# A change to a kernel

A Trainium2 kernel in raw Bass. Each change is traced through the code before it is run; then its result is given, and at the end why.

## The inputs

From the reference program:

~~~python
D_MODEL = 1024
BATCH = 1
SEQ = 1024
DEPTH = 1
DEC_BATCH = 8
DEC_SEQ = 4
PAST_LEN = 8192
PAGE_SIZE = 128
D_A = D_MODEL // 2
H_A = 4
DK = D_A // H_A
DV = D_A // H_A
D_B = D_MODEL - D_A
POOL_WINDOWS = (2, 4, 8, 16)
POOL_GROUP = D_B // len(POOL_WINDOWS)
POOL_HIST = max(POOL_WINDOWS) - 1
D_MIX = D_A + D_B
D_IN = 4 * D_A + D_B
CHUNK = 64
N_EXPERTS = 32
TOP_K = 4
D_FF = 1024
SWIGLU_LIMIT = 7.0
SWIGLU_ALPHA = 1.702
EPS = 1e-6
kernel_name = "hymba_hgrn2_pool_moe_adaln_step"
_drawn_inputs = setup_inputs
def setup_inputs(seed: int = 0) -> dict:
    key = jax.random.key(seed)
    ks = jax.random.split(key, 24)
    f32 = jnp.float32
    nrm = lambda k, shp, s: jax.random.normal(k, shp, f32) * s
    return {
        "x_prompt": nrm(ks[0], (BATCH, SEQ, D_MODEL), 1.0),
        "x_sample": nrm(ks[1], (DEC_BATCH, DEC_SEQ, D_MODEL), 1.0),
        "state_hgrn": nrm(ks[2], (DEPTH, DEC_BATCH, H_A, DK, DV), 0.5),
        "state_pool": nrm(ks[3], (DEPTH, DEC_BATCH, POOL_HIST, D_B), 1.0),
        "c_prompt": nrm(ks[4], (BATCH, D_MODEL), 1.0),
        "c_sample": nrm(ks[5], (DEC_BATCH, D_MODEL), 1.0),
        "w_ada": nrm(ks[6], (DEPTH, D_MODEL, 6 * D_MODEL), 0.5 * D_MODEL ** -0.5),
        "b_ada": nrm(ks[7], (DEPTH, 6 * D_MODEL), 0.02),
        "norm1": 1.0 + nrm(ks[8], (DEPTH, D_MODEL), 0.02),
        "norm2": 1.0 + nrm(ks[9], (DEPTH, D_MODEL), 0.02),
        "w_in": nrm(ks[10], (DEPTH, D_MODEL, D_IN), D_MODEL ** -0.5),
        "lower_bounds": nrm(ks[11], (DEPTH + 1, D_A), 0.5),
        "hgrn_norm": 1.0 + nrm(ks[12], (DEPTH, H_A, DV), 0.02),
        "w_pool": nrm(ks[13], (DEPTH, len(POOL_WINDOWS), POOL_GROUP, POOL_GROUP), POOL_GROUP ** -0.5),
        "pool_scale": 1.0 + nrm(ks[14], (DEPTH, D_B), 0.1),
        "w_out": nrm(ks[15], (DEPTH, D_MIX, D_MODEL), D_MIX ** -0.5),
        "w_router": nrm(ks[16], (DEPTH, D_MODEL, N_EXPERTS), D_MODEL ** -0.5),
        "b_router": nrm(ks[17], (DEPTH, N_EXPERTS), 0.01),
        "w_gu": nrm(ks[18], (DEPTH, N_EXPERTS, D_MODEL, 2 * D_FF), D_MODEL ** -0.5),
        "b_gu": nrm(ks[19], (DEPTH, N_EXPERTS, 2 * D_FF), 0.02),
        "w_down": nrm(ks[20], (DEPTH, N_EXPERTS, D_FF, D_MODEL), D_FF ** -0.5),
        "b_down": nrm(ks[21], (DEPTH, N_EXPERTS, D_MODEL), 0.02),
        "final_norm": 1.0 + nrm(ks[22], (D_MODEL,), 0.02),
    }
def setup_inputs(seed=0):
    import zlib
    import numpy as np
    out = dict(_drawn_inputs(seed))
    spreads = {}
    factors = {'norm1': 3.156,
     'norm2': 3.0,
     'hgrn_norm': 5.531,
     'b_router': 20.056,
     'b_gu': 8.0,
     'b_down': 42.403,
     'final_norm': 7.897}
    for name, (base, spread) in spreads.items():
        noise = np.random.default_rng([zlib.crc32(name.encode()), seed]).standard_normal(out[name].shape)
        drawn = base * np.exp(spread * noise) if base else spread * noise
        out[name] = __import__('jax').numpy.asarray(drawn.astype(out[name].dtype))
    for name, factor in factors.items():
        out[name] = (out[name] * factor).astype(out[name].dtype)
    return out
~~~

## The kernel

This version passes the check below. Parts that the changes do not touch are left out, as marked.

~~~python
from contextlib import ExitStack
import concourse.bass as bass
from concourse import mybir
F32 = mybir.dt.float32
F32R = mybir.dt.float32r
I32 = mybir.dt.int32
U32 = mybir.dt.uint32
ALU = mybir.AluOpType
ACT = mybir.ActivationFunctionType
AX = mybir.AxisListType.X
P = 128
D = 1024
# ... lines 13 to 18 left out
NTOK = 1024
NB, TS = 8, 4
NS = NB * TS
TILES = NTOK // P
# ... lines 23 to 26 left out
E = 32
TOPK = 4
# ... lines 29 to 39 left out
BLOCKS = (1, 2, 4, 8, 16, 32, 64)
# ... lines 41 to 51 left out
def modulation(nc, a, scratch):
# ... lines 53 to 55 left out
    with ExitStack() as ctx:
        def sb(name, shape, dt=F32):
            return ctx.enter_context(nc.sbuf_tensor(name, shape, dt))
# ... lines 59 to 71 left out
        def _(sp):
            sp.dma_start(c9[0:1, :], a["c_prompt"]).then_inc(s["c_in"], 16)
            sp.dma_start(c9[1:NC, :], a["c_sample"]).then_inc(s["c_in"], 16)
            with sp.Fori(0, NP // BUF) as i:
                for j in range(BUF):
# ... lines 77 to 80 left out
                    sp.dma_start(bada[j][:, :], a["b_ada"][0:1, cols].broadcast_to([NC, 512])).then_inc(s[f"b_in{j}"], 16)
        @block.gpsimd
        def _(pool):
# ... lines 84 to 88 left out
            pool.iota(blank[:, :, 1], [[1, SLOTS // P]], base=NT * TOPK, channel_multiplier=SLOTS // P).then_inc(s["blank"], 1)
            pool.wait_ge(s["blank"], 1)
            pool.dma_start(scratch["slots"].rearrange("(p n) c -> p n c", p=P), blank[:, :, :]).then_inc(s["list_out"], 16)
            pool.wait_ge(s["list_out"], 16)
        @block.tensor
        def _(pe):
            for j in range(BUF):
                pe.sem_inc(s[f"w_free{j}"], 1)
# ... lines 97 to 111 left out
        def _(act):
            act.wait_ge(s["c_in"], 32)
            act.activation(sig[:, :], c9[:, :], ACT.Sigmoid).then_inc(s["c_sig"], 1)
            with act.Fori(0, NP // BUF) as i:
                for j in range(BUF):
                    act.wait_ge(s[f"mod{j}"], i + 1)
                    act.dma_start(scratch["mod"][:, bass.ds((i * BUF + j) * 512, 512)], modt[j][:, :]).then_inc(s[f"mod_out{j}"], 16)
# ... lines 119 to 121 left out
        def _(dve):
            for j in range(BUF):
                dve.sem_inc(s[f"mod_free{j}"], 1)
                dve.sem_inc(s[f"mod_out{j}"], 16)
# ... lines 126 to 129 left out
            with dve.Fori(0, NP // BUF) as i:
                for j in range(BUF):
# ... lines 132 to 134 left out
                    dve.tensor_tensor(modt[j][:, :], pm[j][0:NC, :], bada[j][:, :], ALU.add).then_inc(s[f"mod{j}"], 1)
                    dve.engine_nop().then_inc(s[f"mod_free{j}"], 1)
    s.clear()
def mixing(nc, a, scratch, out, keep):
    s = Signals(nc, "mix")
    with ExitStack() as ctx:
        def sb(name, shape, dt=F32):
            return ctx.enter_context(nc.sbuf_tensor(name, shape, dt))
        probs, pdense = keep["probs"], keep["pdense"]
# ... lines 144 to 150 left out
        b_rt = sb("b_rt", [P, E])
# ... lines 152 to 157 left out
        ones = sb("ones", [P, P])
        tri = sb("tri", [P, P])
# ... lines 160 to 163 left out
        iota_e = sb("iota_e", [P, E])
        iota_i = sb("iota_i", [P, E], I32)
        entries = sb("entries", [P, TILES + 1, TOPK, 2], I32)
        slot0 = sb("slot0", [P, E])
# ... lines 168 to 176 left out
        S = sb("S", [P, HW])
# ... lines 178 to 186 left out
        lg = sb("lg", [P, E])
        top = sb("top", [P, 8])
        topi = sb("topi", [P, 8], U32)
        topf = sb("topf", [P, 8])
        sm = sb("sm", [P, 16])
        hot = sb("hot", [P, TOPK * E])
        hotp = sb("hotp", [P, TOPK * E])
        chosen = sb("chosen", [P, E])
        pos = sb("pos", [P, E])
        slotf = sb("slotf", [P, TOPK])
        slotc = sb("slotc", [P, TOPK], I32)
        entry = sb("entry", [P, TOPK, 2], I32)
# ... lines 199 to 206 left out
        pA, pB, pQ, pF, pV, pI, pG, pW = (ctx.enter_context(nc.psum_tensor(n, [P, 512], F32))
# ... lines 208 to 223 left out
        def _(sp):
            sp.dma_start(small[0:2 * H, :], a["lower_bounds"].rearrange("r (h p) -> (r h) p", p=P)).then_inc(s["small_in"], 16)
            sp.dma_start(small[2 * H:3 * H, :], a["pool_scale"].rearrange("o (h p) -> (o h) p", p=P)).then_inc(s["small_in"], 16)
            sp.dma_start(x[:, :], a["norm1"].broadcast_to([P, D])).then_inc(s["rows_in"], 16)
            sp.dma_start(h[:, :], a["norm2"].broadcast_to([P, D])).then_inc(s["rows_in"], 16)
            for dst, m in adds:
                sp.dma_start(dst[:, :], mod[0:1, m * D:(m + 1) * D].broadcast_to([P, D])).then_inc(s["rows_in"], 16)
            sp.dma_start(hnorm[:, :], a["hgrn_norm"].rearrange("o h p -> o (h p)").broadcast_to([P, HW])).then_inc(s["rows_in"], 16)
            sp.dma_start(b_rt[:, :], a["b_router"].broadcast_to([P, E])).then_inc(s["rows_in"], 16)
# ... lines 233 to 241 left out
            def store(t):
                sp.wait_ge(s["x1"], t + 1)
                sp.dma_start(scratch["x1"][bass.ds(t * P, P), :], x[:, :]).then_inc(s["x1_out"], 16)
                sp.wait_ge(s["h2"], t + 1)
                sp.dma_start(scratch["h2"][bass.ds(t * P, P), :], h[:, :]).then_inc(s["h2_out"], 16)
                sp.wait_ge(s["x1_out"], t * 16 + 16)
                sp.sem_inc(s["met"], 1)
            with sp.Fori(0, TILES - 1) as t:
                store(t)
                sp.dma_start(x[:, :], a["x_prompt"][0, bass.ds(t * P + P, P), :]).then_inc(s["x_in"], 16)
            store(TILES - 1)
            sp.wait_ge(s["S"], TILES + 1)
            sp.dma_start(out["S_p"][0, 0].rearrange("h k v -> k h v"), S[:, :].rearrange("p (h v) -> p h v", h=H)).then_inc(s["st_out"], 16)
            sp.wait_ge(s["h2_out"], 16 * (TILES + 1))
            sp.wait_ge(s["h2T_ps"], TILES)
            sp.dma_start(x[0:NS, :], a["norm1"].broadcast_to([NS, D])).then_inc(s["rows_s"], 16)
            sp.dma_start(h[0:NS, :], a["norm2"].broadcast_to([NS, D])).then_inc(s["rows_s"], 16)
            for dst, m in adds:
                for j in range(NB):
                    sp.dma_start(dst[j * TS:(j + 1) * TS, :], mod[1 + j:2 + j, m * D:(m + 1) * D].broadcast_to([TS, D])).then_inc(s["rows_s"], 16)
            sp.wait_ge(s["rows_s_set"], 1)
            sp.dma_start(x[0:NS, :], a["x_sample"].rearrange("b t d -> (b t) d")).then_inc(s["x_in"], 16)
            sp.wait_ge(s["g_mm"], TILES + 1)
# ... lines 265 to 267 left out
            sp.wait_ge(s["x1"], TILES + 1)
            sp.dma_start(scratch["x1"][NTOK:NT, :], x[0:NS, :]).then_inc(s["x1_out"], 16)
            sp.wait_ge(s["h2"], TILES + 1)
            sp.dma_start(scratch["h2"][NTOK:NT, :], h[0:NS, :]).then_inc(s["h2_out"], 16)
# ... lines 272 to 274 left out
            sp.dma_start(scratch["table"], tab_f[:, :]).then_inc(s["tab_out"], 16)
            sp.wait_ge(s["tab_out"], 16)
# ... lines 277 to 282 stand in the diff
                pe.wait_ge(s["w_pool"], 16)
                pe.wait_ge(s["pool_d"], done)
                for m in range(H):
                    last = pe.matmul(pV[:, m * T:(m + 1) * T], w_pool[:, m, :], pw1[:, m * T:(m + 1) * T], start=True, stop=True)
                last.then_inc(s["pool_mm"], 1)
            pe.wait_ge(s["h1"], done)
            for kt in range(KT):
                bank = (pA, pB)[kt // 4]
# ... lines 291 to 294 left out
            for bank, first, name in ((pF, HW, "f_mm"), (pQ, 0, "q_mm"), (pV, 4 * HW, "v_mm")):
                pe.wait_ge(s[f"w_in{first // HW}"], 16)
                for m in range(H):
                    for kt in range(KT):
# ... lines 299 to 304 stand in the diff
                    last = pe.matmul(bank[0:T, :], hT[:, kt * T:(kt + 1) * T], w_in[:, kt, first:first + HW],
                                     start=(kt == 0), stop=(kt == KT - 1))
                last.then_inc(s[name], 1)
            if sample:
                pe.wait_ge(s["hist_in"], 16)
                for m in range(H):
                    last = pe.transpose(pB[:, m * NB * HIST:(m + 1) * NB * HIST], hist[:, m * P:(m + 1) * P], ident[0:NB * HIST, 0:NB * HIST])
                last.then_inc(s["hist_ps"], 1)
                pe.wait_ge(s["vtc"], 1)
                for m in range(H):
                    last = pe.transpose(pA[0:NS, m * P:(m + 1) * P], vtc[:, m * NS:(m + 1) * NS], ident[:, :])
# ... lines 316 to 353 left out
            else:
                pe.wait_ge(s["Qz"], 1)
                pe.wait_ge(s["s0_in"], 16)
                for m in range(H):
                    for j in range(NB):
                        pe.matmul(pI[0:T, m * P:(m + 1) * P], Qz[:, (m * NB + j) * NS:(m * NB + j + 1) * NS], S0[:, j, m, :],
                                  start=(j == 0), stop=False)
                    last = pe.matmul(pI[0:T, m * P:(m + 1) * P], A[0:T, m * T:(m + 1) * T], v[0:T, m * P:(m + 1) * P], start=False, stop=True)
# ... lines 362 to 381 left out
            for n, bank in enumerate((pW, pQ)):
                for kt in range(KT):
                    last = pe.matmul(bank[0:T, :], mixT[:, kt * T:(kt + 1) * T], w_out[:, kt, n * 512:(n + 1) * 512],
                                     start=(kt == 0), stop=(kt == KT - 1))
                last.then_inc(s["out_mm"], 1)
            pe.wait_ge(s["h2"], done)
            for kt in range(KT):
                bank = (pA, pB)[kt // 4]
                last = pe.transpose(bank[:, (kt % 4) * T:(kt % 4 + 1) * T], h[0:T, kt * P:(kt + 1) * P], ident[0:T, 0:T])
            last.then_inc(s["h2T_ps"], 1)
            pe.wait_ge(s["h2T_lo"], done)
            pe.wait_ge(s["h2T_hi"], done)
            pe.wait_ge(s["w_rt"], 16)
# ... lines 395 to 403 stand in the diff
            pe.wait_ge(s["consts"], 1)
# ... lines 405 to 423 stand in the diff
            def decays():
                act.wait_ge(s["f"], done)
                act.activation(lf[:, 0:n], f[:, 0:n], ACT.Ln).then_inc(s["lf"], 1)
                act.wait_ge(s["b"], done)
                act.activation(eb[:, 0:n], b[:, 0:n], ACT.Exp).then_inc(s["eb"], 1)
                act.wait_ge(s["dk"], done)
                act.activation(dk[:, 0:n], dk[:, 0:n], ACT.Exp).then_inc(s["ek"], 1)
            def gates():
                act.wait_ge(s["g_mm"], done)
                act.activation(gs[0:T, :], pG[0:T, :], ACT.Sigmoid).then_inc(s["sgg"], 1)
            act.wait_ge(s["x_in"], 16 * done if isinstance(t, int) else t * 16 + 16)
# ... lines 435 to 440 stand in the diff
            act.activation(sgq[:, 0:n], pQ[:, 0:n], ACT.Sigmoid).then_inc(s["sgq"], 1)
            if not sample:
                decays()
            act.wait_ge(s["v_mm"], done)
            if not sample:
                act.wait_ge(s["carried"], done)
                act.activation(vx[:, :, HIST:HIST + T], pV[:, 0:n].rearrange("p (h t) -> p h t", h=H), ACT.Copy).then_inc(s["vx"], 1)
            act.wait_ge(s["i_mm"], done)
            act.activation(v[0:T, :], pI[0:T, :], ACT.Copy).then_inc(s["v"], 1)
            if sample:
                gates()
                act.activation(vtc, pV[:, 0:n], ACT.Copy).then_inc(s["vtc"], 1)
                act.activation(vxs[:, :, :, HIST:HIST + TS], pV[:, 0:n].rearrange("p (h b t) -> p h b t", h=H, b=NB), ACT.Copy)
                act.wait_ge(s["hist_ps"], 1)
                act.activation(vxs[:, :, :, 0:HIST], pB[:, 0:H * NB * HIST].rearrange("p (h b t) -> p h b t", h=H, b=NB), ACT.Copy).then_inc(s["vx"], 1)
                act.wait_ge(s["vrow_s_ps"], 1)
                act.activation(junk[0:NS, 0:HW], pA[0:NS, :], ACT.Copy).then_inc(s["vrow_s"], 1)
# ... lines 458 to 464 left out
            for i in range(len(blocks)):
                act.wait_ge(s["dlev"], level + i + 1)
                act.activation(lev[i % 2][:, 0:n], lev[i % 2][:, 0:n], ACT.Exp).then_inc(s["elev"], 1)
# ... lines 468 to 472 left out
            for m in range(H):
                last = act.activation(junk[0:T, m * P:(m + 1) * P], pI[0:T, m * P:(m + 1) * P], ACT.Square,
                                      accum_out=ss[0:T, 2 + m:3 + m])
            last.then_inc(s["sso"], 1)
            act.wait_ge(s["sso"], done)
            act.activation(rs[0:T, 2:2 + H], ss[0:T, 2:2 + H], ACT.Sqrt, scale=1.0 / P, bias=eps[0:T, :]).then_inc(s["rooto"], 1)
            act.wait_ge(s["oT_ps"], done)
            act.activation(mixT[:, 0:n], pA[:, 0:n], ACT.Copy).then_inc(s["oT"], 1)
            act.wait_ge(s["x1"], done)
# ... lines 482 to 495 stand in the diff
            act.wait_ge(s["vrow"], 1)
# ... lines 497 to 508 stand in the diff
            def gates():
# ... lines 510 to 515 left out
            dve.scalar_tensor_tensor(out=h[0:T, :], in0=x[0:T, :], scalar=rs[0:T, 0:1], in1=mul1[0:T, :], op0=ALU.mult, op1=ALU.mult).then_inc(s["h0"], 1)
            dve.wait_ge(s["h0"], done)
# ... lines 518 to 523 stand in the diff
            last.then_inc(s["f"], 1)
            dve.wait_ge(s["sgq"], done)
# ... lines 526 to 528 left out
            dve.tensor_tensor_scan(b[:, 0:n], rmask[:, 0:n], lf[:, 0:n], 0.0, ALU.mult, ALU.add).then_inc(s["b"], 1)
            dve.wait_ge(s["b"], done)
            bg = b[:, 0:n].rearrange("p (g c) -> p g c", c=G)
            dve.tensor_tensor(dk[:, 0:n].rearrange("p (g c) -> p g c", c=G), bg[:, :, G - 1:G].broadcast_to([P, n // G, G]), bg, ALU.subtract).then_inc(s["dk"], 1)
# ... lines 533 to 535 left out
            def take(i):
# ... lines 537 to 539 left out
                dve.sem_inc(s["met"], 1)
                mask = ident if i == 0 else masks[i - 1]
                dve.copy_predicated(A[0:T, 0:n].rearrange("p (h t) -> p h t", h=H),
                                    mask[0:T, 0:T].bitcast(I32).unsqueeze(1).broadcast_to([T, H, T]),
                                    (pQ if i == 0 else lvl_ps[i % 2])[0:T, 0:n].rearrange("p (h t) -> p h t", h=H)).then_inc(s["lvl"], 1)
            for i, B in enumerate(blocks):
# ... lines 546 to 549 left out
                dve.tensor_tensor(dl, border.broadcast_to(list(left.shape)), left, ALU.subtract)
                dve.tensor_tensor(dr, right, border.broadcast_to(list(left.shape)), ALU.subtract).then_inc(s["dlev"], 1)
# ... lines 552 to 557 left out
            if not sample:
                gates()
                dve.wait_ge(s["S_mm"], done)
                for m in range(H):
                    last = dve.scalar_tensor_tensor(out=S[:, m * P:(m + 1) * P], in0=S[:, m * P:(m + 1) * P], scalar=eb[:, (m + 1) * T - 1:(m + 1) * T],
                                                    in1=pG[:, m * P:(m + 1) * P], op0=ALU.mult, op1=ALU.add)
# ... lines 564 to 567 left out
            for m in range(H):
                last = dve.scalar_tensor_tensor(out=o[0:T, m * P:(m + 1) * P], in0=pI[0:T, m * P:(m + 1) * P], scalar=rs[0:T, 2 + m:3 + m],
# ... lines 570 to 572 left out
            for m in range(H):
                last = dve.tensor_scalar(mixT[:, n + m * T:n + (m + 1) * T], pV[:, m * T:(m + 1) * T], cols[:, 2 * H + m:2 * H + m + 1], None, ALU.mult)
            last.then_inc(s["pool_y"], 1)
            if sample:
                for j in range(NB):
                    dve.wait_ge(s["S_s_mm"], j + 1)
                    bank = (pG, pF)[j % 2]
                    for m in range(H):
                        c = m * NS + j * TS + TS - 1
                        dve.scalar_tensor_tensor(out=S0[:, j, m, :], in0=S0[:, j, m, :], scalar=eb[:, c:c + 1],
                                                 in1=bank[:, m * P:(m + 1) * P], op0=ALU.mult, op1=ALU.add).then_inc(s["S_s"], 1)
# ... lines 584 to 588 left out
            dve.tensor_tensor(x[0:T, :], x[0:T, :], h[0:T, :], ALU.add).then_inc(s["x1"], 1)
            dve_norm(dve, T, 1, 1, "2", done)
            dve.wait_ge(s["r2"], done)
            dve.scalar_tensor_tensor(out=h[0:T, :], in0=x[0:T, :], scalar=rs[0:T, 1:2], in1=mul2[0:T, :], op0=ALU.mult, op1=ALU.mult).then_inc(s["h20"], 1)
            dve.wait_ge(s["h20"], done)
# ... lines 594 to 641 stand in the diff
            dve.sem_inc(s["slotc_free"], 1)
            dve.wait_ge(s["cnt"], 1)
            dve.reciprocal(icnt[:, :, :], icnt[:, :, :]).then_inc(s["icnt_r"], 1)
# ... lines 645 to 652 left out
            dve.tensor_scalar(oml[:, :], lb[:, :], -1.0, 1.0, ALU.mult, ALU.add)
            dve.wait_ge(s["rows_in"], 16 * 9)
            dve.scalar_tensor_tensor(out=mul1[:, :], in0=mul1[:, :], scalar=1.0, in1=x[:, :], op0=ALU.add, op1=ALU.mult)
# ... lines 656 to 662 stand in the diff
            dve.scalar_tensor_tensor(out=mul2[0:NS, :], in0=mul2[0:NS, :], scalar=1.0, in1=h[0:NS, :], op0=ALU.add, op1=ALU.mult).then_inc(s["rows_s_set"], 1)
# ... lines 664 to 669 stand in the diff
            dve.wait_ge(s["slotc"], TILES + 1)
            dve.tensor_tensor(cnt[:, :], slot0[:, :], region0[:, :], ALU.subtract).then_inc(s["im0"], 1)
# ... lines 672 to 674 left out
            for c in range(1, REGION // ITEM):
# ... lines 676 to 678 left out
                dve.tensor_tensor(im["m"][:, :], im["m"][:, :], im["t"][:, :], ALU.add).then_inc(s["im0"], 1)
                step += 1
                dve.wait_ge(s["im0"], step)
            dve.tensor_tensor_scan(im["cum"][:, :], ones[:, 0:E], im["m"][:, :], 0.0, ALU.mult, ALU.add).then_inc(s["im1"], 1)
# ... lines 683 to 685 left out
            dve.tensor_reduce(ic[0:M, 0:1], im["le"][0:M, :], AX, ALU.add)
            dve.tensor_tensor(im["lem"][0:M, :], im["le"][0:M, :], im["m"][0:M, :], ALU.mult).then_inc(s["im1"], 1)
            dve.wait_ge(s["im1"], 3)
            dve.tensor_reduce(ic[0:M, 1:2], im["lem"][0:M, :], AX, ALU.add)
            dve.tensor_scalar(im["hot"][0:M, :], iota_e[0:M, :], ic[0:M, 0:1], None, ALU.is_equal).then_inc(s["im1"], 1)
            dve.wait_ge(s["im1"], 4)
            dve.tensor_tensor(ic[0:M, 2:3], iota_p[0:M, 0:1], ic[0:M, 1:2], ALU.subtract)
            dve.tensor_tensor(im["hot"][0:M, :], im["hot"][0:M, :], cnt[0:M, :], ALU.mult).then_inc(s["im1"], 1)
            dve.wait_ge(s["im1"], 5)
            dve.tensor_reduce(ic[0:M, 3:4], im["hot"][0:M, :], AX, ALU.add)
# ... lines 696 to 699 left out
            dve.scalar_tensor_tensor(out=ic[0:M, 6:7], in0=ic[0:M, 0:1], scalar=float(REGION), in1=ic[0:M, 4:5], op0=ALU.mult, op1=ALU.add)
            dve.tensor_scalar(ic[0:M, 7:8], ic[0:M, 0:1], float(E), float(IDLE), ALU.is_equal, ALU.mult)
            dve.tensor_scalar(ic[0:M, 8:9], ic[0:M, 5:6], float(SIZES[0]), None, ALU.is_gt).then_inc(s["im1"], 1)
            step = 8
            for size in SIZES[1:-1]:
                dve.wait_ge(s["im1"], step)
                dve.tensor_tensor(ic[0:M, 7:8], ic[0:M, 7:8], ic[0:M, 8:9], ALU.add).then_inc(s["im1"], 1)
# ... lines 707 to 710 left out
            dve.tensor_tensor(ic[0:M, 7:8], ic[0:M, 7:8], ic[0:M, 8:9], ALU.add).then_inc(s["im1"], 1)
            dve.wait_ge(s["im1"], step + 1)
# ... lines 713 to 721 stand in the diff
            pool.wait_ge(s["q"], done)
            pool.wait_ge(s["eb"], done)
# ... lines 724 to 737 left out
            src = vxs if sample else vx[:, :, :].unsqueeze(2)
# ... lines 739 to 742 left out
            for g, w in enumerate(WINDOWS):
# ... lines 744 to 749 left out
                pool.tensor_tensor(dst, c[:, :, :, sh:width], c[:, :, :, 0:nw], ALU.add).then_inc(s["win"], 1)
# ... lines 751 to 758 left out
            if not sample:
                pool.wait_ge(s["pool_d"], done)
                pool.sem_inc(s["met"], 1)
# ... lines 762 to 767 left out
            if sample:
# ... lines 769 to 775 left out
                last.then_inc(s["Qz"], 1)
                pool.wait_ge(s["v"], done)
# ... lines 778 to 790 stand in the diff
            pool.memset(ones[:, :], 1.0)
            pool.memset(tri[:, :], 1.0)
# ... lines 793 to 801 left out
            pool.affine_select(out=tri[:, :], in_=tri[:, :], compare_op=ALU.is_gt, fill=0.0,
# ... lines 803 to 810 left out
            rights = [(B, m[:, :].rearrange("p (j two c) -> p j two c", two=2, c=B)[:, :, 1, :]) for B, m in zip(BLOCKS, masks)]
# ... lines 812 to 823 left out
            pool.iota(iota_i[:, :], [[1, E]], base=0, channel_multiplier=0)
            pool.iota(entries[:, :, :, 0], [[P, TILES + 1], [0, TOPK]], base=0, channel_multiplier=1)
            pool.iota(entries[:, :, :, 1], [[P * TOPK, TILES + 1], [1, TOPK]], base=0, channel_multiplier=TOPK)
# ... lines 827 to 830 left out
            pool.tensor_copy(iota_e[:, :], iota_i[:, :])
# ... lines 832 to 834 left out
            pool.tensor_scalar(slot0[:, :], iota_e[:, :], float(REGION), 0.0, ALU.mult, ALU.add)
            pool.tensor_scalar(region0[:, :], iota_e[:, :], float(REGION), 0.0, ALU.mult, ALU.add)
            for g, w in enumerate(WINDOWS):
                last = pool.tensor_scalar(icnt[:, g, :], wd[:, 0:P], float(w), 1.0, ALU.min, ALU.mult)
            last.then_inc(s["cnt"], 1)
# ... lines 840 to 849 stand in the diff
    s = Signals(nc, "moe")
    UNITS, GU = FT + 4, FT
# ... lines 852 to 854 left out
    with ExitStack() as ctx:
        def sb(name, shape, dt=F32):
            return ctx.enter_context(nc.sbuf_tensor(name, shape, dt))
        def ps(name):
            return ctx.enter_context(nc.psum_tensor(name, [P, 512], F32))
# ... lines 860 to 903 left out
        def _(sp):
            sp.dma_start(table[:, :], scratch["table"].rearrange("i c -> (i c)").unsqueeze(0)).then_inc(s["table"], 16)
# ... lines 906 to 911 left out
            def load_bias(e):
                sp.dma_start(brow[:, :], bgu_view[bass.ds(e, 1)].rearrange("o j p -> (o j) p")).then_inc(s["brow"], 16)
            def load_slots(item):
                first = field(sp, item, 2, SLOTS - ITEM)
                for m in range(2):
                    sp.dma_start(idx[:, m, :], scratch["slots"][bass.ds(first + m * P, P), :]).then_inc(s["idx"], 16)
# ... lines 918 to 924 left out
            with sp.Fori(0, ITEMS) as i:
                cls = field(sp, i, 0, IDLE)
                with sp.If(cls < IDLE):
# ... lines 928 to 938 left out
                    with sp.If(field(sp, i + 1, 0, IDLE) == IDLE):
                        for j in range(RAW):
                            sp.wait_ge(s[f"raw{j}"], i * 64 + 96)
                        sp.sem_inc(s["met"], 1)
        @block.gpsimd
        def _(pool):
# ... lines 945 to 948 left out
            def gather(item, m):
                pool.wait_ge(s["idx"], item * 32 + 32)
                pool.sem_inc(s["met"], 1)
                pool.indirect_dma_start(xg[m][:, :], None, scratch["h2"][:, :],
                                        bass.IndirectOffsetOnAxis(ap=idx[:, m, 0:1], axis=0)).then_inc(s["xg"], 16)
            def item(i, n):
                for j in range(GU + 1):
                    if j < GU:
                        c = j % 2
                        pool.wait_ge(s["read"], i * UNITS + j + 1 + BANKS)
                        pool.sem_inc(s["met"], 1)
# ... lines 960 to 966 left out
                    if j == 1:
                        pool.wait_ge(s["y_out"], i * 32 + 32)
                        pool.sem_inc(s["y_free"], 1)
                        pool.wait_ge(s["x_ps"], i * 4 + 4)
                        pool.sem_inc(s["met"], 1)
# ... lines 972 to 977 left out
                pool.sem_inc(s["met"], 1)
# ... lines 979 to 983 left out
                with pool.If(field(pool, i + 1, 0, IDLE) == IDLE):
                    pool.wait_ge(s["y_out"], i * 32 + 64)
                    pool.sem_inc(s["met"], 1)
# ... lines 987 to 989 left out
            pool.dma_start(dest[:, :], scratch["slots"][0:P, :]).then_inc(s["y_out"], 32)
            pool.sem_inc(s["alo"], 2)
            per_class(pool, item)
        @block.tensor
        def _(pe):
# ... lines 995 to 1006 left out
            def transpose_bias(item):
                pe.wait_ge(s["brow"], item * 16 + 16)
                pe.wait_ge(s["xlo"], item * 4 + 3)
                pe.sem_inc(s["met"], 1)
# ... lines 1011 to 1058 left out
            pe.sem_inc(s["unit_mm"], 1)
# ... lines 1060 to 1064 left out
        def _(act):
# ... lines 1066 to 1085 left out
            def item(i, n):
                for k in range(UNITS):
# ... lines 1088 to 1099 left out
                    for u in range(2):
                        part, to = pz[k % BANKS][u][:, 1, 0:n], low[c][u][:, 0:n]
                        if k < GU:
                            act.activation(to, part, ACT.Identity, bias=bcol[:, u * FT + k:u * FT + k + 1]).then_inc(s[f"low{u}"], 1)
# ... lines 1104 to 1115 left out
            act.sem_inc(s["y0"], 1)
# ... lines 1117 to 1124 left out
        def _(dve):
# ... lines 1126 to 1139 left out
            def finish(i, n, j):
# ... lines 1141 to 1143 left out
                dve.scalar_tensor_tensor(out=act1[j % 2][:, 0:n], in0=up[j % 2][:, 0:n], scalar=1.0, in1=glu[j % 2][:, 0:n],
                                         op0=ALU.add, op1=ALU.mult).then_inc(s["act"], 1)
# ... lines 1146 to 1153 left out
            def item(i, n):
                for k in range(UNITS):
# ... lines 1156 to 1170 left out
                    dve.tensor_tensor(to0[:, 0:n], bank0[:, 0, 0:n], low[c][0][:, 0:n], ALU.add).then_inc(s["add0"], 1)
                    dve.wait_ge(s["low1"], i * UNITS + k + 1)
                    dve.tensor_tensor(to1[:, 0:n], bank1[:, 0, 0:n], low[c][1][:, 0:n], ALU.add).then_inc(s["read"], 1)
# ... lines 1174 to 1180 left out
            dve.sem_inc(s["read"], BANKS)
            dve.sem_inc(s["y1"], 1)
# ... lines 1183 to 1190 left out
def combination(nc, a, scratch, out, keep):
    with ExitStack() as ctx:
        def sb(name, shape, dt=F32):
            return ctx.enter_context(nc.sbuf_tensor(name, shape, dt))
# ... lines 1195 to 1197 left out
        probs, pdense, ident = keep["probs"], keep["pdense"], keep["ident"]
# ... lines 1199 to 1201 left out
        pr, pd, pT = two("pr", [P, TOPK]), two("pd", [P, E]), two("pT", [E, P])
# ... lines 1203 to 1231 left out
        def _(sp):
            sp.dma_start(gate2[:, :], scratch["mod"][0:1, G2 * D:].broadcast_to([P, D])).then_inc(s["rows"], 16)
            for j in range(NB):
                sp.dma_start(gate2_s[j * TS:(j + 1) * TS, :], scratch["mod"][1 + j:2 + j, G2 * D:].broadcast_to([TS, D])).then_inc(s["rows"], 16)
            sp.dma_start(fnorm[:, :], a["final_norm"].unsqueeze(0).broadcast_to([P, D])).then_inc(s["rows"], 16)
            sp.dma_start(bdown[:, :], a["b_down"][0]).then_inc(s["rows"], 16)
            def tile(i, u, T, t, sample):
                sp.wait_ge(s[f"sum{u}"], i + 1)
                rows = scratch["y"].rearrange("(t c) d -> t (c d)", c=TOPK)
                sp.dma_start(yk[u][0:T, :, :].rearrange("p c d -> p (c d)"), rows[NTOK:NT, :] if sample else rows[bass.ds(t * P, P), :]).then_inc(s[f"yk{u}"], 16)
# ... lines 1242 to 1245 left out
        def _(pool):
            for u in range(2):
                pool.sem_inc(s[f"sum{u}"], 1)
# ... lines 1249 to 1314 left out
def build(nc, a, out):
    def dram(name, shape, dt=F32):
        return nc.dram_tensor(name, shape, dt, kind="Internal").ap()
    scratch = {
# ... lines 1319 to 1325 left out
    with ExitStack() as ctx:
        keep = {
            "probs": ctx.enter_context(nc.sbuf_tensor("probs", [P, TILES + 1, TOPK], F32)),
            "pdense": ctx.enter_context(nc.sbuf_tensor("pdense", [P, TILES + 1, E], F32)),
            "ident": ctx.enter_context(nc.sbuf_tensor("ident", [P, P], F32)),
# ... lines 1331 to 1352 left out
~~~

## The check

Each version is built for the chip and then run in the instruction-level simulator with its race detector on. The run must end, and the outputs must be finite and agree with the reference within bounds. A version can fail by a data race, a semaphore race, a deadlock, NaN or inf, wrong values, a read of memory that it has not written, or a refusal by the build. The simulator fills memory that was never written with NaN and refuses most reads of bytes that still belong to an earlier tile.

## Change 1, to the kernel above

~~~diff
--- before.py
+++ after.py
@@ -277,6 +277,11 @@
             sp.wait_ge(s["st_out"], 16 * 3)
             sp.wait_ge(s["x1_out"], 16 * (TILES + 1))
             sp.wait_ge(s["h2_out"], 16 * (TILES + 2))
+        def pe_route(pe, t, T):
+            done = t + 1
+            pe.wait_ge(s["chosen"], done)
+            pe.matmul(pB[0:T, 0:E], tri[0:T, 0:T], chosen[0:T, :], start=True, stop=True)
+            pe.matmul(pB[:, E:2 * E], ones[0:T, :], chosen[0:T, :], start=True, stop=True).then_inc(s["rank_mm"], 1)
         def pe_tile(pe, t, T, G, blocks, sample):
             done = t + 1
             def pooling():
@@ -299,6 +304,10 @@
                         last = pe.matmul(bank[:, m * T:(m + 1) * T], w_in[:, kt, first + m * P:first + (m + 1) * P],
                                          hT[:, kt * T:(kt + 1) * T], start=(kt == 0), stop=(kt == KT - 1))
                 last.then_inc(s[name], 1)
+                if name == "f_mm" and t is not 0:
+                    pe_route(pe, t - 1, P)
+            if t is not 0:
+                pe.wait_ge(s["lg"], t)
             for bank, first, name in ((pI, 2 * HW, "i_mm"), (pG, 3 * HW, "g_mm")):
                 pe.wait_ge(s[f"w_in{first // HW}"], 16)
                 for kt in range(KT):
@@ -395,9 +404,6 @@
             for kt in range(KT):
                 last = pe.matmul(pI[0:T, 0:E], hT[:, kt * T:(kt + 1) * T], w_rt[:, kt, :], start=(kt == 0), stop=(kt == KT - 1))
             last.then_inc(s["router_mm"], 1)
-            pe.wait_ge(s["chosen"], done)
-            pe.matmul(pV[0:T, 0:E], tri[0:T, 0:T], chosen[0:T, :], start=True, stop=True)
-            pe.matmul(pV[:, E:2 * E], ones[0:T, :], chosen[0:T, :], start=True, stop=True).then_inc(s["rank_mm"], 1)
         LV = len(BLOCKS) + 1
         @block.tensor
         def _(pe):
@@ -405,19 +411,24 @@
             pe.wait_ge(s["small_in"], 32)
             pe.transpose(pA[:, 0:3 * H], small[:, :], ident[0:3 * H, 0:3 * H]).then_inc(s["cols_ps"], 1)
             pe.wait_ge(s["cols"], 1)
-            with pe.Fori(0, TILES) as t:
+            pe_tile(pe, 0, P, P, BLOCKS, False)
+            with pe.Fori(1, TILES) as t:
                 pe_tile(pe, t, P, P, BLOCKS, False)
-            pe.wait_ge(s["rank_used"], TILES)
             for m in range(H):
                 last = pe.transpose(pB[:, m * P:(m + 1) * P], vx[:, m, HIST:HIST + P], ident[:, :])
             last.then_inc(s["vrow_ps"], 1)
             pe.wait_ge(s["vrow"], 1)
             pe_tile(pe, TILES, NS, TS, BLOCKS_S, True)
+            pe_route(pe, TILES, NS)
         def act_norm(act, src, T, col, done, tag):
             act.activation(junk[0:T, :], src, ACT.Square,
                            accum_out=ss[0:T, col:col + 1]).then_inc(s["ss" + tag], 1)
             act.wait_ge(s["ss" + tag], done)
             act.activation(rs[0:T, col:col + 1], ss[0:T, col:col + 1], ACT.Sqrt, scale=1.0 / D, bias=eps[0:T, :]).then_inc(s["root" + tag], 1)
+        def act_route(act, t, T):
+            done = t + 1
+            act.wait_ge(s["nmax"], done)
+            act.activation(sm[0:T, 1:5], top[0:T, 0:TOPK], ACT.Exp, bias=sm[0:T, 0:1], accum_out=sm[0:T, 5:6]).then_inc(s["etop"], 1)
         def act_tile(act, t, T, G, blocks, sample):
             done = t + 1
             n = H * T
@@ -435,6 +446,8 @@
             act_norm(act, x[0:T, :], T, 0, done, "1")
             act.wait_ge(s["hT_ps"], done)
             act.activation(hT[:, 0:4 * T], pA[:, 0:4 * T], ACT.Copy).then_inc(s["hT_lo"], 1)
+            if t is not 0:
+                act_route(act, t - 1, P)
             act.wait_ge(s["f_mm"], done)
             act.activation(sgf[:, 0:n], pF[:, 0:n], ACT.Sigmoid).then_inc(s["sgf"], 1)
             act.wait_ge(s["q_mm"], done)
@@ -482,14 +495,13 @@
             act_norm(act, x[0:T, :], T, 1, done, "2")
             act.wait_ge(s["h2T_ps"], done)
             act.activation(hT[:, 0:4 * T], pA[:, 0:4 * T], ACT.Copy).then_inc(s["h2T_lo"], 1)
-            act.wait_ge(s["nmax"], done)
-            act.activation(sm[0:T, 1:5], top[0:T, 0:TOPK], ACT.Exp, bias=sm[0:T, 0:1], accum_out=sm[0:T, 5:6]).then_inc(s["etop"], 1)
         @block.scalar
         def _(act):
             act.wait_ge(s["lbd"], 1)
             act.activation(lb[:, :], lbd[:, :], ACT.Sigmoid).then_inc(s["lb"], 1)
             act.wait_ge(s["consts"], 1)
-            with act.Fori(0, TILES) as t:
+            act_tile(act, 0, P, P, BLOCKS, False)
+            with act.Fori(1, TILES) as t:
                 act_tile(act, t, P, P, BLOCKS, False)
             act.wait_ge(s["vrow_ps"], 1)
             act.activation(junk[:, 0:HW], pB[:, :], ACT.Copy).then_inc(s["vrow"], 1)
@@ -497,12 +509,57 @@
             act.dma_start(out["H_p"][0, 0], junk[P - HIST:P, 0:HW]).then_inc(s["vrow_out"], 16)
             act.wait_ge(s["vrow_out"], 16)
             act_tile(act, TILES, NS, TS, BLOCKS_S, True)
+            act_route(act, TILES, NS)
         def halves(ap, B):
             w = ap.rearrange("p (j two c) -> p j two c", two=2, c=B)
             return w[:, :, 0, :], w[:, :, 1, :], w[:, :, 0, B - 1:B]
         def dve_norm(dve, T, c, n, tag, done):
             dve.wait_ge(s["root" + tag], done)
             dve.reciprocal(rs[0:T, c:c + n], rs[0:T, c:c + n]).then_inc(s["r" + tag], 1)
+        def dve_route(dve, t, T):
+            done = t + 1
+            dve.wait_ge(s["router_mm"], done)
+            dve.tensor_tensor(lg[0:T, :], pI[0:T, 0:E], b_rt[0:T, :], ALU.add).then_inc(s["lg"], 1)
+            dve.wait_ge(s["lg"], done)
+            dve.sem_inc(s["met"], 1)
+            dve.max(top[0:T, :], lg[0:T, :]).then_inc(s["top"], 1)
+            dve.wait_ge(s["top"], done)
+            dve.tensor_scalar(sm[0:T, 0:1], top[0:T, 0:1], -1.0, None, ALU.mult).then_inc(s["nmax"], 1)
+            dve.max_index(topi[0:T, :], top[0:T, :], lg[0:T, :]).then_inc(s["topi"], 1)
+            dve.wait_ge(s["topi"], done)
+            dve.tensor_copy(topf[0:T, :], topi[0:T, :]).then_inc(s["topf"], 1)
+            dve.wait_ge(s["etop"], done)
+            dve.reciprocal(sm[0:T, 6:7], sm[0:T, 5:6]).then_inc(s["rsum"], 1)
+            dve.wait_ge(s["rsum"], done)
+            pr = probs[0:T, bass.ds(t, 1), :] if not isinstance(t, int) else probs[0:T, t:t + 1, :]
+            dve.tensor_scalar(sm[0:T, 8:12], sm[0:T, 1:5], sm[0:T, 6:7], None, ALU.mult).then_inc(s["prob"], 1)
+            dve.wait_ge(s["topf"], done)
+            dve.wait_ge(s["prob"], done)
+            dve.tensor_copy(pr, sm[0:T, 8:12].unsqueeze(1))
+            for c in range(TOPK):
+                dve.tensor_scalar(hot[0:T, c * E:(c + 1) * E], iota_e[0:T, :], topf[0:T, c:c + 1], None, ALU.is_equal)
+                last = dve.tensor_scalar(hotp[0:T, c * E:(c + 1) * E], iota_e[0:T, :], topf[0:T, c:c + 1], sm[0:T, 8 + c:9 + c], ALU.is_equal, ALU.mult)
+            last.then_inc(s["hot"], 1)
+            dve.wait_ge(s["hot"], done)
+            dve.tensor_reduce(chosen[0:T, :], hot[0:T, :].rearrange("p (c e) -> p e c", c=TOPK), AX, ALU.add).then_inc(s["chosen"], 1)
+            pd = pdense[0:T, bass.ds(t, 1), :] if not isinstance(t, int) else pdense[0:T, t:t + 1, :]
+            dve.tensor_reduce(pos[0:T, :], hotp[0:T, :].rearrange("p (c e) -> p e c", c=TOPK), AX, ALU.add).then_inc(s["pd"], 1)
+            dve.wait_ge(s["pd"], done)
+            dve.tensor_copy(pd, pos[0:T, :].unsqueeze(1)).then_inc(s["pd_kept"], 1)
+            dve.wait_ge(s["rank_mm"], done)
+            dve.wait_ge(s["pd_kept"], done)
+            dve.tensor_tensor(pos[0:T, :], pB[0:T, 0:E], slot0[0:T, :], ALU.add).then_inc(s["pos"], 1)
+            dve.wait_ge(s["pos"], done)
+            dve.tensor_tensor(hot[0:T, :].rearrange("p (c e) -> p c e", c=TOPK), hot[0:T, :].rearrange("p (c e) -> p c e", c=TOPK),
+                              pos[0:T, :].unsqueeze(1).broadcast_to([T, TOPK, E]), ALU.mult).then_inc(s["hotpos"], 1)
+            dve.tensor_tensor(slot0[:, :], slot0[:, :], pB[:, E:2 * E], ALU.add).then_inc(s["rank_used"], 1)
+            dve.wait_ge(s["hotpos"], done)
+            dve.tensor_reduce(slotf[0:T, :], hot[0:T, :].rearrange("p (c e) -> p c e", c=TOPK), AX, ALU.add).then_inc(s["slotf"], 1)
+            dve.wait_ge(s["slotf"], done)
+            dve.wait_ge(s["slotc_free"], done)
+            en = entries[:, bass.ds(t, 1)] if not isinstance(t, int) else entries[:, t:t + 1]
+            dve.tensor_copy(entry[:, :, :].rearrange("p c w -> p (c w)"), en.rearrange("p o c w -> p (o c w)"))
+            dve.tensor_copy(slotc[0:T, :], slotf[0:T, :]).then_inc(s["slotc"], 1)
         def dve_tile(dve, t, T, G, blocks, sample):
             done = t + 1
             n = H * T
@@ -518,6 +575,8 @@
             dve.tensor_tensor(h[0:T, :], h[0:T, :], add1[0:T, :], ALU.add).then_inc(s["h1"], 1)
             dve.wait_ge(s["hT_ps"], done)
             dve.tensor_copy(hT[:, 4 * T:8 * T], pB[:, 0:4 * T]).then_inc(s["hT_hi"], 1)
+            if t is not 0:
+                dve_route(dve, t - 1, P)
             dve.wait_ge(s["sgf"], done)
             for m in range(H):
                 last = dve.tensor_scalar(f[:, m * T:(m + 1) * T], sgf[:, m * T:(m + 1) * T], oml[:, m:m + 1], lb[:, m:m + 1], ALU.mult, ALU.add)
@@ -594,48 +653,6 @@
             dve.tensor_tensor(h[0:T, :], h[0:T, :], add2[0:T, :], ALU.add).then_inc(s["h2"], 1)
             dve.wait_ge(s["h2T_ps"], done)
             dve.tensor_copy(hT[:, 4 * T:8 * T], pB[:, 0:4 * T]).then_inc(s["h2T_hi"], 1)
-            dve.wait_ge(s["router_mm"], done)
-            dve.tensor_tensor(lg[0:T, :], pI[0:T, 0:E], b_rt[0:T, :], ALU.add).then_inc(s["lg"], 1)
-            dve.wait_ge(s["lg"], done)
-            dve.sem_inc(s["met"], 1)
-            dve.max(top[0:T, :], lg[0:T, :]).then_inc(s["top"], 1)
-            dve.wait_ge(s["top"], done)
-            dve.tensor_scalar(sm[0:T, 0:1], top[0:T, 0:1], -1.0, None, ALU.mult).then_inc(s["nmax"], 1)
-            dve.max_index(topi[0:T, :], top[0:T, :], lg[0:T, :]).then_inc(s["topi"], 1)
-            dve.wait_ge(s["topi"], done)
-            dve.tensor_copy(topf[0:T, :], topi[0:T, :]).then_inc(s["topf"], 1)
-            dve.wait_ge(s["etop"], done)
-            dve.reciprocal(sm[0:T, 6:7], sm[0:T, 5:6]).then_inc(s["rsum"], 1)
-            dve.wait_ge(s["rsum"], done)
-            pr = probs[0:T, bass.ds(t, 1), :] if not isinstance(t, int) else probs[0:T, t:t + 1, :]
-            dve.tensor_scalar(sm[0:T, 8:12], sm[0:T, 1:5], sm[0:T, 6:7], None, ALU.mult).then_inc(s["prob"], 1)
-            dve.wait_ge(s["topf"], done)
-            dve.wait_ge(s["prob"], done)
-            dve.tensor_copy(pr, sm[0:T, 8:12].unsqueeze(1))
-            for c in range(TOPK):
-                dve.tensor_scalar(hot[0:T, c * E:(c + 1) * E], iota_e[0:T, :], topf[0:T, c:c + 1], None, ALU.is_equal)
-                last = dve.tensor_scalar(hotp[0:T, c * E:(c + 1) * E], iota_e[0:T, :], topf[0:T, c:c + 1], sm[0:T, 8 + c:9 + c], ALU.is_equal, ALU.mult)
-            last.then_inc(s["hot"], 1)
-            dve.wait_ge(s["hot"], done)
-            dve.tensor_reduce(chosen[0:T, :], hot[0:T, :].rearrange("p (c e) -> p e c", c=TOPK), AX, ALU.add).then_inc(s["chosen"], 1)
-            pd = pdense[0:T, bass.ds(t, 1), :] if not isinstance(t, int) else pdense[0:T, t:t + 1, :]
-            dve.tensor_reduce(pos[0:T, :], hotp[0:T, :].rearrange("p (c e) -> p e c", c=TOPK), AX, ALU.add).then_inc(s["pd"], 1)
-            dve.wait_ge(s["pd"], done)
-            dve.tensor_copy(pd, pos[0:T, :].unsqueeze(1)).then_inc(s["pd_kept"], 1)
-            dve.wait_ge(s["rank_mm"], done)
-            dve.wait_ge(s["pd_kept"], done)
-            dve.tensor_tensor(pos[0:T, :], pV[0:T, 0:E], slot0[0:T, :], ALU.add).then_inc(s["pos"], 1)
-            dve.wait_ge(s["pos"], done)
-            dve.tensor_tensor(hot[0:T, :].rearrange("p (c e) -> p c e", c=TOPK), hot[0:T, :].rearrange("p (c e) -> p c e", c=TOPK),
-                              pos[0:T, :].unsqueeze(1).broadcast_to([T, TOPK, E]), ALU.mult).then_inc(s["hotpos"], 1)
-            dve.tensor_tensor(slot0[:, :], slot0[:, :], pV[:, E:2 * E], ALU.add).then_inc(s["rank_used"], 1)
-            dve.wait_ge(s["hotpos"], done)
-            dve.tensor_reduce(slotf[0:T, :], hot[0:T, :].rearrange("p (c e) -> p c e", c=TOPK), AX, ALU.add).then_inc(s["slotf"], 1)
-            dve.wait_ge(s["slotf"], done)
-            dve.wait_ge(s["slotc_free"], done)
-            en = entries[:, bass.ds(t, 1)] if not isinstance(t, int) else entries[:, t:t + 1]
-            dve.tensor_copy(entry[:, :, :].rearrange("p c w -> p (c w)"), en.rearrange("p o c w -> p (o c w)"))
-            dve.tensor_copy(slotc[0:T, :], slotf[0:T, :]).then_inc(s["slotc"], 1)
         @block.vector
         def _(dve):
             dve.sem_inc(s["h2_out"], 16)
@@ -656,7 +673,8 @@
             dve.scalar_tensor_tensor(out=mul2[:, :], in0=mul2[:, :], scalar=1.0, in1=h[:, :], op0=ALU.add, op1=ALU.mult).then_inc(s["x_free"], 1)
             dve.wait_ge(s["x_free"], 1)
             dve.wait_ge(s["consts"], 1)
-            with dve.Fori(0, TILES) as t:
+            dve_tile(dve, 0, P, P, BLOCKS, False)
+            with dve.Fori(1, TILES) as t:
                 dve_tile(dve, t, P, P, BLOCKS, False)
             dve.wait_ge(s["rows_s"], 16 * (2 + 5 * NB))
             dve.scalar_tensor_tensor(out=mul1[0:NS, :], in0=mul1[0:NS, :], scalar=1.0, in1=x[0:NS, :], op0=ALU.add, op1=ALU.mult)
@@ -664,6 +682,7 @@
             dve.wait_ge(s["rows_s_set"], 1)
             dve.memset(A[0:NS, 0:H * NS], 0.0)
             dve_tile(dve, TILES, NS, TS, BLOCKS_S, True)
+            dve_route(dve, TILES, NS)
             M = ITEMS + 1
             dve.wait_ge(s["rank_used"], TILES + 1)
             cnt = pos
@@ -713,9 +732,21 @@
             dve.tensor_copy(tab_f[:, 0:1], ic[0:M, 7:8])
             dve.tensor_scalar(tab_f[:, 1:2], ic[0:M, 0:1], float(E - 1), None, ALU.min)
             dve.tensor_scalar(tab_f[:, 2:3], ic[0:M, 6:7], float(SLOTS - ITEM), None, ALU.min).then_inc(s["items"], 1)
+        def pool_route(pool, t, T):
+            done = t + 1
+            pool.wait_ge(s["slotc"], done)
+            pool.sem_inc(s["met"], 1)
+            for c in range(TOPK):
+                pool.indirect_dma_start(scratch["slots"][:, :], bass.IndirectOffsetOnAxis(ap=slotc[0:T, c:c + 1], axis=0),
+                                        entry[0:T, c, :], None).then_inc(s["listed"], 16)
+        def pool_listed(pool, t):
+            pool.wait_ge(s["listed"], 64 * t + 64)
+            pool.sem_inc(s["slotc_free"], 1)
         def pool_tile(pool, t, T, G, blocks, sample):
             done = t + 1
             n = H * T
+            if t is not 0:
+                pool_route(pool, t - 1, P)
             pool.wait_ge(s["f"], done)
             pool.sem_inc(s["met"], 1)
             pool.tensor_scalar(k[:, 0:n], f[:, 0:n], -1.0, 1.0, ALU.mult, ALU.add).then_inc(s["k"], 1)
@@ -778,13 +809,8 @@
                 for j in range(NB):
                     last = pool.tensor_scalar(Vz[:, j, :], v[0:NS, :], seqmask[:, j:j + 1], 0.0, ALU.mult, ALU.add)
                 last.then_inc(s["Vz"], 1)
-            pool.wait_ge(s["slotc"], done)
-            pool.sem_inc(s["met"], 1)
-            for c in range(TOPK):
-                pool.indirect_dma_start(scratch["slots"][:, :], bass.IndirectOffsetOnAxis(ap=slotc[0:T, c:c + 1], axis=0),
-                                        entry[0:T, c, :], None).then_inc(s["listed"], 16)
-            pool.wait_ge(s["listed"], 64 * t + 64)
-            pool.sem_inc(s["slotc_free"], 1)
+            if t is not 0:
+                pool_listed(pool, t - 1)
         @block.gpsimd
         def _(pool):
             pool.memset(ident[:, :], 0.0)
@@ -840,10 +866,14 @@
             pool.wait_ge(s["icnt_r"], 1)
             pool.engine_nop().then_inc(s["consts"], 1)
             pool.sem_inc(s["carried"], 1)
-            with pool.Fori(0, TILES) as t:
+            def prompt_tile(t):
                 pool_tile(pool, t, P, P, BLOCKS, False)
                 pool.tensor_copy(vx[:, :, 0:HIST], vx[:, :, P:P + HIST]).then_inc(s["carried"], 1)
+            prompt_tile(0)
+            with pool.Fori(1, TILES) as t:
+                prompt_tile(t)
             pool_tile(pool, TILES, NS, TS, BLOCKS_S, True)
+            pool_route(pool, TILES, NS)
             pool.wait_ge(s["listed"], 64 * (TILES + 1))
     s.clear()
 def experts(nc, a, scratch):
~~~

### Trace

1. The hunks, in order.
- `pe_route` is new: it waits `chosen` and writes the rank matmuls to pB columns 0 to 63 (they went to pV), incrementing `rank_mm`.
- In `pe_tile`, `pe_route(pe, t - 1, P)` runs after f_mm, and a wait `lg >= t` stands before the i_mm and g_mm loop.
- The old rank matmuls leave the tail of `pe_tile`.
- PE driver: tile 0 is peeled, the loop runs 1 to 7, `rank_used >= TILES` is removed, and a final `pe_route(pe, TILES, NS)` is added.
- `act_route` is new, called after the hT_lo copy; it uses top, sm and `etop`. ACT is peeled the same way.
- `dve_route` is new, called after hT_hi. It reads pI, then pB, and uses lg, top, hot, hotp, chosen, pos, slot0, slotc, entry. The old block is removed.
- `pool_route` opens `pool_tile` and `pool_listed` closes it, both for t - 1. The Pool loop is peeled.

2. Indices. For t = 1 the route gets 0, so `done` is 1; in the loop t - 1 stays an expression and `bass.ds` takes it; in the sample tile it is 7, an int, so `probs[0:T, 7:8, :]` is used. The last call has t = 8 and T = 32. All nine tiles are routed once. Python evaluates `t is not 0` as false for the peeled tile and true for the loop variable.

3. Is there a cycle between engines in tile 1? DVE finishes hT_hi, and router_mm of tile 0 is already queued on PE, so lg, top and nmax follow. ACT, after hT_lo, waits `nmax >= 1` and gives etop. DVE gives `chosen`. PE needs hT for f_mm, then `chosen >= 1`, and gives rank_mm. DVE goes on to slotc, then waits for sgf, which ACT produces from f_mm after act_route. Nothing here waits on a later product of the waiting engine.

4. The list buffers. `dve.sem_inc(s["slotc_free"], 1)` makes 1 at the start. Route 0 needs 1. Pool tile 1 issues the DMAs after `slotc >= 1` and `pool_listed(0)` waits for 64, raising slotc_free to 2; route 1 in tile 2 needs 2. Route 7 in the sample tile needs 8, and listed(7) makes 9 for route 8. The last Pool wait is 64 * 9 = 576, matching nine groups of four DMAs. entry and slotc are rewritten only after the earlier DMAs land, so this closes on `dve.wait_ge(s["slotc_free"], done)`.

5. pI. router_mm of tile t - 1 leaves logits in pI, and DVE reads them in tile t. The next printed PE write to pI is i_mm, behind `pe.wait_ge(s["lg"], t)`. For t = 1 that needs one increment, made by the very instruction that reads pI. Ordered.

6. Small buffers. ACT writes sm[:, 1:6] only after nmax of the same route; DVE issued its older reads of sm before producing that nmax and had waited on their results through hot and pd. PE reads `chosen`; the next write of `chosen` comes after DVE waited rank_mm. slot0 is read by pos and then updated on DVE, with a wait on `pos` between. The removal of the old block took no wait away with it except inside the moved code.

7. pB before the rank matmuls. The transposes of h fill pB, and DVE empties it with `dve.tensor_copy(hT[:, 4 * T:8 * T], pB[:, 0:4 * T])`. DVE issues `chosen` later on its own queue, after many waited instructions, and PE waits `chosen`. The write into pB columns 0 to 63 therefore follows the copy.

8. pB after the rank matmuls, prompt tiles. DVE reads it in `dve.tensor_tensor(pos[0:T, :], pB[0:T, 0:E], ...)` and `dve.tensor_tensor(slot0[:, :], slot0[:, :], pB[:, E:2 * E], ALU.add).then_inc(s["rank_used"], 1)`. The tail transposes into pB sit behind `pe.wait_ge(s["h2"], done)`, and DVE produces h2 much later, with semaphore waits between. PE work in the middle, lines 316 to 353, is left out; whether it uses pB earlier cannot be settled.

9. The removed `rank_used >= TILES`. It stood before the vx transposes into pB. At that point the latest rank in pB is route 6, read before h2 of tile 7, for which PE waited; the h2T copy of pB is covered by h2T_hi. The removal does no harm at that place. Does anything further on need such a wait for route 7?

10. The sample tile, t = 8. PE runs f_mm, then `pe_route(pe, 7, P)`, which waits `chosen >= 8` and writes pB[:, 0:64]. Its next waits are on the other w_in groups (weights already resident), then `lg >= 8`, met before `chosen` was. After q_mm, v_mm, i_mm and g_mm come these lines:
`pe.wait_ge(s["hist_in"], 16)`
`last = pe.transpose(pB[:, m * NB * HIST:(m + 1) * NB * HIST], hist[...], ...)`
With HIST = 15 and NB = 8, m = 0 writes columns 0 to 119 of pB, exactly over the rank columns 0 to 63.

11. What orders DVE's reads of route 7 before that write? They come after rank_mm. From rank_mm to the transposes PE waits on no DVE product: the w_in waits, lg and hist_in are the only ones, and lg was raised before the reads. `rank_used` is no longer waited on by PE anywhere printed. The h1 wait of tile 8 is also too early, since dve_route(7) now runs after h1; before the change, the route of tile 7 preceded h1 on DVE and thereby ordered PE.

12. Could hist_in carry the order? It counts a DMA of the history. Its issue is in a left-out part. If it is issued by SP after `sp.wait_ge(s["g_mm"], TILES + 1)`, that chain holds only PE matmuls and earlier DVE work, not rank_used. No printed line makes a load of history depend on DVE's rank reads.

13. Would time hide it? PE has four matmul groups between, some microseconds, while DVE has a few short instructions, and DVE waits on pd_kept and pos. The reads probably finish first in time. That is duration, not ordering, and the race detector looks for an order between a PE write and a DVE read of the same bytes. The Trainium skill's PSUM page says that the chip does not arbitrate: a TensorE write meeting a VectorE access in one bank and quadrant raises a collision, so software must guard the bank by semaphore.

14. The final `pe_route(pe, 8, NS)` writes pB behind `chosen >= 9`, after h2T_hi of the sample tile; rank reads follow rank_mm, and no later PE write to pB is printed. The two matmuls use 32 rows and all 128 output partitions as before, both with start=True into disjoint columns, so nothing accumulates across them.

15. Weighed: deadlock, list buffers, pI and indices all close. What remains is pB in the sample tile, where the history transposes overwrite rank columns that DVE may still be reading, with no semaphore between. It exists on every schedule as a missing order. The forecast is a data race on pB, unless the unseen hist_in path supplies the order.

Verdict before the run: it fails with a data race (chance of passing: 14 in 100).

### Result

The version failed with a data race.

~~~text
PsumBankConflict: PSUM bank conflict (core 0): PE WRITE(pB) and the earlier DVE READ(pB) both use PSUM bank 1, partitions 0-31, and nothing orders them: the earlier instruction is DVE instruction #671 and engine PE is only synchronized with DVE instructions through #666.
Prior Instruction I-1837 : DVE TensorTensor out=[dt.float32@slot0_set:[[32, 128], [1, 32]]] in=[dt.float32@slot0_set:[[32, 128], [1, 32]], dt.float32@pB_set+32:[[512, 128], [1, 32]]] op=AluOpType.add  update:S[mix_rank_used]++1
Current Instruction I-1084 :  PE Matmult wait:S[mix_hist_in]>=16 out=[dt.float32@pB_set:[[512, 128], [1, 120]]] in=[dt.float32@ident_set:[[128, 120], [1, 120]], dt.float32@w_in_set+12288:[[20480, 120], [1, 128]]] start_tensor_calc=True stop_tensor_calc=True is_transpose=True tile_size=(128, 128) tile_position=(0, 0) 
~~~

## Trying a fix

Steps 10 and 11 found it. DVE #671 is route 7's `slot0` update, reading pB columns 32 to 63 and raising `mix_rank_used`; the PE transpose waiting `mix_hist_in` writes columns 0 to 119, and PE is synchronized with DVE only through #666.

~~~diff
--- before.py
+++ after.py
@@ -316,4 +316,5 @@
                 last.then_inc(s[name], 1)
             if sample:
+                pe.wait_ge(s["rank_used"], t)
                 pe.wait_ge(s["hist_in"], 16)
                 for m in range(H):
~~~

In the sample tile t is 8, and the eighth `rank_used` comes from route 7's last read of pB; its `pos` read was already waited on. Route 7 needs only `rank_mm` 8 and ACT's `etop`, both given before this wait matters, so no cycle forms. The ninth increment needs `rank_mm` 9, queued on PE after the wait, so the count is safe. What remains is a later fault in left-out lines that relied on the moved `chosen` wait. Chance of passing: 86 in 100.

The patched version passed the check.

The run bears out the cause: with `pe.wait_ge(s["rank_used"], t)` before the history transposes the check passes, though the patched version was not run on a chip. The patch cures the fault. It holds back only the sample tile's history transposes and what PE issues after them; the prompt tiles keep the delayed routing. The forecast's "Route 7 needs only `rank_mm` 8 and ACT's `etop`" is false: it also waits for `router_mm` 8, which PE gave in tile 7, so still no cycle forms.

## Why change 1 failed

The rule comes from the message and the PSUM page: two engines that use one bank and quadrant need a semaphore between them. The chip does not arbitrate, so an overlap would raise PSUM_COLLISION; harm on a chip was not tried.

The passing kernel kept ranks in pV and ran route 7 at the end of its own tile, before DVE's `h1` of the sample tile, for which PE waited. PE also waited for `rank_used >= TILES` before that tile. In the new order that wait could not stay there, because the eighth count needs `rank_mm` 8, which PE now gives later, inside the sample tile.

The trace in hindsight. Steps 10 and 11 decided it, and the patched version passes with just the wait that step 11 found missing.

Step 14 is false in "The two matmuls use 32 rows and all 128 output partitions": the `tri` matmul writes `pB[0:T, 0:E]`, 32 partitions; only the `ones` matmul writes 128. The verdict does not rest on it.

Step 12 guessed at the unseen issue of the history load; the first result settles that `hist_in` carries no such order. Step 8 left pB use in unprinted lines open; the patched version's pass shows no fault there. Step 13's guess that the reads come first agrees with the message, which calls the DVE read the earlier one; its durations were not measured. Its "of the same bytes" is too narrow: the message reports two uses of one bank and one group of partitions, and disjoint columns of that bank would need the same order. The counts in steps 4 and 9 hold.

To carry over. When a read of PSUM is delayed, or the data it reads moves to another bank, follow every other engine to its next access of that bank and quadrant, special last tile included, and find a wait, direct or through a chain, that orders that access after the final read.
